# Merging the kernel's semaphores: one PE event counter, per-bank copy counters, and shared setup, V-load and store counters

A Trainium2 kernel in Tile, reviewed for correctness before it was run.

## The reference

~~~python
import numpy as np
def setup_inputs():
    batch, n_heads, seq, head_dim = 8, 12, 1024, 64
    return {
        "attn_weights": np.random.randn(batch, n_heads, seq, seq).astype(np.float32),
        "v": np.random.randn(batch, n_heads, seq, head_dim).astype(np.float32),
    }
def reference(attn_weights: np.ndarray, v: np.ndarray) -> np.ndarray:
    return np.einsum('bhqs,bhsd->bhqd', attn_weights, v).astype(np.float32)
import numpy as _np_drawn
_drawn = setup_inputs
def setup_inputs():
    _np_drawn.random.seed(5946337)
    return _drawn()
~~~

## The kernel before

This version passed the check below.

~~~python
from contextlib import ExitStack
import concourse.bass as bass
import concourse.tile as tile
from concourse import bass_utils, mybir
from concourse.bass import ds, ts
from concourse._compat import with_exitstack
@with_exitstack
def kernel_body(
    ctx: ExitStack,
    tc: tile.TileContext,
    attn_weights: bass.AP,
    v: bass.AP,
    out: bass.AP,
):
    nc = tc.nc
    fp32 = mybir.dt.float32
    bf16 = mybir.dt.bfloat16
    PE, DVE, ACT = (getattr(mybir.EngineType, x) for x in ("PE", "DVE", "Activation"))
    B, H, Q, S = attn_weights.shape
    D = v.shape[-1]
    NH = B * H
    P = 128
    VH = 4
    VP = P // VH
    G = Q // VP // 2
    GH = G // 2
    HP = P // 2
    KW = S // (2 * P)
    SB = S // P
    V8 = 2 * VH
    VB = S // (P // V8) // SB
    VR = 32
    NV = NH // VH
    NU = 2 * NV
    HELD_FROM = NV - 8
    BY_SYNC = NV - 4
    NO = 8 + 2
    V_SLOT = 4
    V_AT_ONCE = 4
    V_LOADS = {2: 2, **{q: V_AT_ONCE for q in range(V_AT_ONCE, NV, V_AT_ONCE)}}
    HALVED = NU - 2
    TOGETHER = 8
    BURSTS = {8: ((0, 8),), 16: ((8, 2), (10, 6))}
    ENDS = [2 * q + 2 for q in BURSTS] + [HALVED]
    WHOLE = [n - m for m, n in zip([0] + ENDS, ENDS)]
    def slot(q):
        return q % NO
    attn_q = attn_weights.rearrange("b (hq four) (p r) s -> (b hq) (four p) (r s)", four=VH, p=VP)
    out_q = out.rearrange("b (hq four) (p r) d -> (b hq) (four p) (r d)", four=VH, p=VP)
    out_h = out.rearrange("b h q d -> (b h) q d")
    def out_n(q, fours):
        return out_h[ds(q * VH, fours * VH)].rearrange(
            "(n four) (p r) d -> (four p) n (r d)", four=VH, p=VP
        )
    v_h = v.rearrange("b h q d -> (b h) q d")
    def v_n(q, fours):
        return v_h[ds(q * VH, fours * VH)].rearrange(
            "(n eight) (p r) d -> (eight p) n (r d)", eight=V8, p=P // V8
        )
    def on_dve(g):
        return g % 8 in (0, 2, 4, 5, 7)
    def count_of(g):
        return sum(on_dve(x) == on_dve(g) for x in range(g + 1))
    PER_DVE = sum(on_dve(g) for g in range(G))
    PER_ACT = G - PER_DVE
    sem = tc.alloc_semaphore
    sb = lambda name, shape, dt: nc.alloc_sbuf_tensor(name, shape, dt).ap()
    ident = sb("ident", [P, P], fp32)
    spread = sb("spread", [P, V8, P + VB - 1], bf16)
    abf = [sb(f"abf{i}", [P, G, S], bf16) for i in range(2)]
    at = sb("at", [P, G, KW, P, 2], bf16)
    vr = sb("vr", [P, V_AT_ONCE // 2, VB, SB * D], bf16)
    vbf = sb("vbf", [P, SB, VH, D], bf16)
    ot = sb("ot", [P, GH, P], fp32)
    osb = sb("osb", [P, NO, 2 * G, D], fp32)
    v32 = osb[:, V_SLOT].rearrange("p r d -> p (r d)")
    v_first = v_n(0, 2)[:, 0].rearrange("p (half x) -> p half x", half=2)
    vr_first = vr[:, 0].rearrange("p (half b) x -> p half (b x)", half=2)
    bank = [nc.alloc_psum_tensor(f"bank{i}", [P, 512], fp32).ap() for i in range(8)]
    pt = [b.rearrange("p (k j) -> p k j", k=KW) for b in bank[:4]]
    po = bank[4:6]
    px = bank[6:8]
    s_abf = [sem(f"s_abf{i}") for i in range(2)]
    s_second = {n: sem(f"s_second{n}") for n in range(HALVED, NU)}
    s_v0, s_v, s_cast = sem("s_v0"), sem("s_v"), sem("s_cast")
    s_osb = sem("s_osb")
    s_held, s_end = sem("s_held"), sem("s_end")
    s_t = {True: sem("s_t_dve"), False: sem("s_t_act")}
    s_sp, s_m = sem("s_sp"), sem("s_m")
    s_back = sem("s_back")
    s_cp = [sem(f"s_cp{g}") for g in range(G - 4)]
    s_last, s_ot, s_vbf = sem("s_last"), sem("s_ot"), sem("s_vbf")
    s_out, s_fin = sem("s_out"), sem("s_fin")
    s_const, s_vr = sem("s_const"), sem("s_vr")
    s_half, s_free = sem("s_half"), sem("s_free")
    nc.sync.dma_start(out=v32, in_=v_first[:, 0])
    with tc.tile_critical(sync_engine=mybir.EngineType.Pool, no_gpsimd_drain=True):
        pe = nc.tensor
        def transpose_g(a, g, n):
            if g >= 4:
                pe.wait_ge(s_cp[g - 4], n)
            words = a[:, g].bitcast(fp32).rearrange("p (c k) -> p k c", k=KW)
            for k in range(KW):
                last = pe.matmul(
                    out=pt[g % 4][:, k],
                    lhsT=words[:, k],
                    rhs=ident,
                    is_transpose=True,
                    start=(k == 0),
                    stop=(k == KW - 1),
                )
            last.then_inc(s_t[on_dve(g)])
        def spread_v(n, banks):
            for pair in ((0, 2), (1, 3)):
                for b in range(VB):
                    for h in pair:
                        j = n % 2 * VH + h
                        rows = ds(j * (P // V8) // VR * VR, VR)
                        last = pe.matmul(
                            out=banks[h],
                            lhsT=spread[rows, j, ds(VB - 1 - b, P)],
                            rhs=vr[rows, n // 2, b],
                            start=(b == 0),
                            stop=(b == VB - 1),
                        )
                        if b == VB - 1:
                            last.then_inc(s_sp)
        def transpose_back(parts=((0, 4, px[0]), (4, 4, px[1]))):
            for j0, jn, ps in parts:
                for j in range(jn):
                    last = pe.matmul(
                        out=ps[:, ds(j * P, P)],
                        lhsT=ot[:, j0 + j],
                        rhs=ident,
                        is_transpose=True,
                        start=(j == 0),
                        stop=(j == jn - 1),
                    )
                last.then_inc(s_back)
        def multiply(outs, h, half):
            n = 0
            for kw in range(KW):
                for par in range(2):
                    last = pe.matmul(
                        out=outs,
                        lhsT=vbf[:, 2 * kw + par, h],
                        rhs=at[:, ds(half * GH, GH), kw, ds(h * VP, VP), par],
                        start=(n == 0),
                        stop=(n == SB - 1),
                    )
                    n += 1
            return last
        def pe_unit(i, n, both, loaded, it):
            pe.wait_ge(*loaded)
            for g in range(G):
                if g == GH:
                    pe.wait_ge(s_half, n)
                transpose_g(abf[i], g, n)
            pe.wait_ge(s_ot, both)
            if i == 0:
                pe.wait_ge(s_vr, it)
                which = pe.snap((it - 1) % V_AT_ONCE)
                with pe.If(which > 1):
                    with pe.If(which > 2):
                        spread_v(3, po + px)
                    with pe.Else():
                        spread_v(2, po + px)
                with pe.Else():
                    with pe.If(which > 0):
                        spread_v(1, po + px)
                    with pe.Else():
                        spread_v(0, po + px)
                pe.wait_ge(s_vbf, it * 4)
            transpose_back()
            pe.wait_ge(s_last, both)
            for hp in range(2):
                for h in range(2):
                    for half in range(2):
                        outs = po[hp][ds(half * D, D), ds(h * GH * VP, GH * VP)]
                        last = multiply(outs, 2 * hp + h, half)
                last.then_inc(s_m)
        pe.wait_ge(s_const, 4)
        with nc.Fori(1, NV + 1, 1, engines=(PE,)) as it:
            loaded = pe.snap(it * 16)
            second = pe.snap(it * 2)
            first = pe.snap(second - 1)
            both = pe.snap(it * 4)
            pe_unit(0, first, pe.snap(both - 2), (s_abf[0], loaded), it)
            pe_unit(1, second, both, (s_abf[1], loaded), it)
        pe.wait_ge(s_ot, 2 * (NU + 1))
        transpose_back()
        def engine(dve):
            eng = nc.vector if dve else nc.scalar
            copy = nc.vector.tensor_copy if dve else nc.scalar.copy
            per = PER_DVE if dve else PER_ACT
            e = 0 if dve else 1
            def spread_copy(h, ps, count):
                eng.wait_ge(s_sp, count)
                copy(
                    out=vbf[:, :, h], in_=ps.rearrange("p (k d) -> p k d", k=SB)
                ).then_inc(s_vbf)
            def back_copy(rows, j0, jn, ps, count):
                eng.wait_ge(s_back, count)
                return copy(
                    out=rows.rearrange("p (half j) d -> p j half d", half=2)[:, ds(j0, jn)],
                    in_=ps[:, ds(0, jn * P)].rearrange("p (j half d) -> p j half d", half=2, d=D),
                )
            def rows_of(n):
                return osb[:, slot(n // 2), ds(n % 2 * G, G)]
            def back_copies(rows, count, free=None):
                if free is not None:
                    eng.wait_ge(s_free, free)
                for k in range(2):
                    last = back_copy(rows, 4 * k, 4, px[k], count + k + 1)
                last.then_inc(s_out)
            def copy_g(g, count):
                eng.wait_ge(s_t[dve], count)
                ins = copy(
                    out=at[:, g].rearrange("c k j two -> c (k j two)"),
                    in_=bank[g % 4].bitcast(bf16),
                )
                if g < G - 4:
                    ins.then_inc(s_cp[g])
                elif g == (G - 1 if dve else G - 2):
                    ins.then_inc(s_last)
            def product(count):
                eng.wait_ge(s_m, count)
                copy(
                    out=ot.rearrange("c j (h p) -> c h j p", h=VH)[:, ds(2 * e, 2)],
                    in_=po[e].rearrange("c (h j p) -> c h j p", h=2, j=GH),
                ).then_inc(s_ot)
            mine = [g for g in range(G) if on_dve(g) == dve]
            def unit(n, base, rows, free):
                of_t, of_sp, of_back, of_m = base
                for g in mine:
                    copy_g(g, of_t + (n * per + count_of(g)))
                if n % 2 == 0:
                    spread_copy(e, po[e], of_sp + (2 * n + 2 * e + 2))
                    spread_copy(2 + e, px[e], of_sp + (2 * n + 2 * e + 2))
                if not dve:
                    back_copies(rows, of_back + 2 * n, free)
                product(of_m + (2 * n + e + 1))
            un = 4
            with nc.Fori(1, NU // un + 1, 1, engines=(DVE if dve else ACT,)) as it:
                base = [eng.snap(it * (un * k) - un * k) for k in (per, 2, 2, 2)]
                if dve:
                    for n in range(un):
                        unit(n, base, None, None)
                else:
                    first = eng.snap((it * 2 - 2) % NO)
                    second = eng.snap((it * 2 - 1) % NO)
                    before = eng.snap((it * 2 + (NO - 3)) % NO)
                    free = eng.snap(it + 0)
                    for n, q in enumerate((before, first, first, second)):
                        rows = osb[:, ds(q, 1), ds((n - 1) % 2 * G, G)].rearrange(
                            "p one r d -> p (one r) d"
                        )
                        unit(n, base, rows, free if n == 1 else None)
            k = 1 - e
            back_copy(rows_of(NU - 1), 4 * k, 4, px[k], 2 * NU + k + 1).then_inc(s_fin)
        nc.vector.memset(ident, 0.0).then_inc(s_const)
        nc.vector.memset(spread, 0.0).then_inc(s_const)
        for h in range(2):
            nc.vector.memset(ot[:, :, ds(h * HP, HP)], 0.0).then_inc(s_ot)
        for half in range(2):
            part = ds(half * (SB * D * VB // 4), SB * D * VB // 4)
            last = nc.vector.tensor_copy(out=vr_first[:, 0, part], in_=v32[:, part])
        last.then_inc(s_cast)
        engine(True)
        engine(False)
        nc.scalar.wait_ge(s_held, 16 * (BY_SYNC - HELD_FROM) // 2)
        pool = nc.gpsimd
        def load_attn(n):
            pieces = [(0, G)] if n < HALVED else [(0, GH), (GH, GH)]
            for g0, gn in pieces:
                pool.dma_start(
                    out=abf[n % 2][:, ds(g0, gn)].rearrange("p g s -> p (g s)"),
                    in_=attn_q[n // 2][:, ds((n % 2 * G + g0) * S, gn * S)],
                ).then_inc(s_abf[n % 2] if g0 == 0 else s_second[n], 16)
        def load_v(q, fours):
            pool.dma_start(
                out=vr[:, ds(q % V_AT_ONCE // 2, fours // 2)].rearrange("p n b x -> p n (b x)"),
                in_=v_n(q, fours),
            ).then_inc(s_v, 16)
        def store(q, fours, eng, done):
            eng.wait_ge(s_out, 2 * (q + fours) + 1)
            at_slot = osb[:, ds(slot(q), fours)].rearrange("p n r d -> p n (r d)")
            eng.dma_start(
                out=out_n(q, fours), in_=at_slot,
                **({"single_packet": True} if eng is pool and fours == 2 else {}),
            ).then_inc(done, 16)
        def store_2(q):
            store(q, 2, pool, s_held)
        load_attn(0)
        pool.dma_start(out=vr_first[:, 1], in_=v_first[:, 1]).then_inc(s_v0, 16)
        load_attn(1)
        tc.wait_critical_data_deps()
        pool.wait_ge(s_const, 2)
        pool.affine_select(
            out=ident,
            in_=ident,
            compare_op=mybir.AluOpType.not_equal,
            fill=1.0,
            base=0,
            pattern=[[-1, P]],
            channel_multiplier=1,
        ).then_inc(s_const)
        pool.wait_ge(s_const, 3)
        pool.affine_select(
            out=spread,
            in_=spread,
            compare_op=mybir.AluOpType.not_equal,
            fill=1.0,
            base=VB - 1,
            pattern=[[-P, V8], [-1, P + VB - 1]],
            channel_multiplier=VB,
        ).then_inc(s_const)
        for n in range(NU - 2):
            q, i = n // 2, n % 2
            if i == 0 and q + 1 in V_LOADS:
                pool.wait_ge(s_sp, 4 * (q + 1))
                load_v(q + 1, V_LOADS[q + 1])
            pool.wait_ge(s_t[True], (n + 1) * PER_DVE)
            load_attn(n + 2)
            if i == 0 and q % TOGETHER == 0 and 0 < q <= HELD_FROM:
                for q0, fours in BURSTS[q]:
                    store(q0, fours, pool, s_osb)
        for q in range(HELD_FROM, BY_SYNC, 2):
            store_2(q)
        pool.drain()
        nc.sync.sem_inc(s_free, NO // 2)
        nc.sync.sem_inc(s_half, WHOLE[0])
        nc.sync.wait_ge(s_cast, 1)
        nc.sync.wait_ge(s_v0, 16)
        nc.sync.sem_inc(s_vr, 2)
        for k in range(1, NV // 2):
            stored = 2 * (k - 1)
            if stored in BURSTS:
                done = list(BURSTS).index(stored)
                nc.sync.wait_ge(s_osb, 16 * sum(len(BURSTS[x]) for x in BURSTS if x <= stored))
                nc.sync.sem_inc(s_free, TOGETHER // 2)
                nc.sync.sem_inc(s_half, WHOLE[done + 1])
            if 2 * k in V_LOADS:
                nc.sync.wait_ge(s_v, 16 * (1 + list(V_LOADS).index(2 * k)))
                nc.sync.sem_inc(s_vr, V_LOADS[2 * k])
        for n in range(HALVED, NU):
            nc.sync.wait_ge(s_second[n], 16)
            nc.sync.sem_inc(s_half)
        nc.sync.wait_ge(s_osb, 16 * sum(len(x) for x in BURSTS.values()))
        store(NV - 4, 2, nc.sync, s_end)
        store(NV - 2, 1, nc.sync, s_end)
        nc.sync.wait_ge(s_fin, 2)
        nc.sync.wait_ge(s_out, NU)
        nc.sync.dma_start(
            out=out_q[NV - 1], in_=osb[:, slot(NV - 1)].rearrange("p r d -> p (r d)")
        ).then_inc(s_end, 16)
        landed = nc.scalar.alloc_register("landed")
        nc.scalar.reg_mov(landed, 16 * 3)
    tc.keep_in_program_order(nc.scalar.wait_ge(s_end, nc.scalar.snap(landed)))
    tc.keep_in_program_order(nc.scalar.sem_inc(s_end, 1))
_INS = ['attn_weights', 'v']
_OUTS = [((8, 12, 1024, 64), 'float32')]
def kernel(**inputs):
    import numpy as _np
    import concourse.bacc as _bacc
    import concourse.tile as _tile
    from concourse import mybir as _mybir
    from concourse.bass_utils import run_bass_kernel_spmd as _run
    nc = _bacc.Bacc("TRN2", target_bir_lowering=False, num_devices=1)
    arrays, args = {}, []
    for name in _INS:
        a = _np.ascontiguousarray(inputs[name])
        if a.dtype.kind in "iu":
            a = a.astype(_np.int64)
        arrays[f"in_{name}_dram"] = a
        args.append(nc.dram_tensor(f"in_{name}_dram", a.shape, _mybir.dt.from_np(a.dtype), kind="ExternalInput").ap())
    for i, (shape, dtype) in enumerate(_OUTS):
        dt = _mybir.dt.from_np(_np.dtype(dtype))
        args.append(nc.dram_tensor(f"out_{i}_dram", shape, dt, kind="ExternalOutput").ap())
    with _tile.TileContext(nc) as tc:
        kernel_body(tc, *args)
    r = _run(nc, [arrays], core_ids=[0])
    got = tuple(r.results[0][f"out_{i}_dram"] for i in range(len(_OUTS)))
    return got[0]
~~~

## The change

The change cuts the number of semaphores in a hand-synchronised attention-weights × V kernel. Every PE group (transposes, V spreads, back-transposes, products) now increments one counter, `s_pe`, and consumers compute the event number they need with `event` and `back_event`. PSUM bank reuse is tracked by four `s_bank` counters instead of one semaphore per group. Setup signals, V loads, held stores and slot-free signals are folded into `s_ot`, `s_vr`, `s_v`, `s_osb`, `s_vbf` and `s_half`, with the waits offset to match.

~~~diff
--- before.py
+++ after.py
@@ -58,12 +58,8 @@
             "(n eight) (p r) d -> (eight p) n (r d)", eight=V8, p=P // V8
         )
     def on_dve(g):
         return g % 8 in (0, 2, 4, 5, 7)
-    def count_of(g):
-        return sum(on_dve(x) == on_dve(g) for x in range(g + 1))
-    PER_DVE = sum(on_dve(g) for g in range(G))
-    PER_ACT = G - PER_DVE
     sem = tc.alloc_semaphore
     sb = lambda name, shape, dt: nc.alloc_sbuf_tensor(name, shape, dt).ap()
     ident = sb("ident", [P, P], fp32)
     spread = sb("spread", [P, V8, P + VB - 1], bf16)
@@ -80,26 +76,28 @@
     pt = [b.rearrange("p (k j) -> p k j", k=KW) for b in bank[:4]]
     po = bank[4:6]
     px = bank[6:8]
     s_abf = [sem(f"s_abf{i}") for i in range(2)]
-    s_second = {n: sem(f"s_second{n}") for n in range(HALVED, NU)}
-    s_v0, s_v, s_cast = sem("s_v0"), sem("s_v"), sem("s_cast")
-    s_osb = sem("s_osb")
-    s_held, s_end = sem("s_held"), sem("s_end")
-    s_t = {True: sem("s_t_dve"), False: sem("s_t_act")}
-    s_sp, s_m = sem("s_sp"), sem("s_m")
-    s_back = sem("s_back")
-    s_cp = [sem(f"s_cp{g}") for g in range(G - 4)]
-    s_last, s_ot, s_vbf = sem("s_last"), sem("s_ot"), sem("s_vbf")
-    s_out, s_fin = sem("s_out"), sem("s_fin")
-    s_const, s_vr = sem("s_const"), sem("s_vr")
-    s_half, s_free = sem("s_half"), sem("s_free")
+    s_v, s_osb, s_end, s_second = sem("s_v"), sem("s_osb"), sem("s_end"), sem("s_second")
+    s_bank = [sem(f"s_bank{b}") for b in range(4)]
+    s_ot, s_vbf, s_out = sem("s_ot"), sem("s_vbf"), sem("s_out")
+    s_pe = sem("s_pe")
+    s_vr, s_half = sem("s_vr"), sem("s_half")
+    EV_BACK = (G + VH, 2 * G + VH + 4)
+    EV_UNIT = (0, G + VH + 4)
+    EV = 2 * (G + 4) + VH
+    def event(n, at):
+        return n // 2 * EV + EV_UNIT[n % 2] + at
+    def back_event(n, at):
+        return n // 2 * EV + EV_BACK[n % 2] + at
+    def second_of(n):
+        return (s_v, 16 * (2 + len(V_LOADS))) if n == HALVED else (s_second, 16)
     nc.sync.dma_start(out=v32, in_=v_first[:, 0])
     with tc.tile_critical(sync_engine=mybir.EngineType.Pool, no_gpsimd_drain=True):
         pe = nc.tensor
-        def transpose_g(a, g, n):
+        def transpose_g(a, g, copied):
             if g >= 4:
-                pe.wait_ge(s_cp[g - 4], n)
+                pe.wait_ge(s_bank[g % 4], copied[g // 4 - 1])
             words = a[:, g].bitcast(fp32).rearrange("p (c k) -> p k c", k=KW)
             for k in range(KW):
                 last = pe.matmul(
                     out=pt[g % 4][:, k],
@@ -108,9 +106,9 @@
                     is_transpose=True,
                     start=(k == 0),
                     stop=(k == KW - 1),
                 )
-            last.then_inc(s_t[on_dve(g)])
+            last.then_inc(s_pe)
         def spread_v(n, banks):
             for pair in ((0, 2), (1, 3)):
                 for b in range(VB):
                     for h in pair:
@@ -123,9 +121,9 @@
                             start=(b == 0),
                             stop=(b == VB - 1),
                         )
                         if b == VB - 1:
-                            last.then_inc(s_sp)
+                            last.then_inc(s_pe)
         def transpose_back(parts=((0, 4, px[0]), (4, 4, px[1]))):
             for j0, jn, ps in parts:
                 for j in range(jn):
                     last = pe.matmul(
@@ -135,9 +133,9 @@
                         is_transpose=True,
                         start=(j == 0),
                         stop=(j == jn - 1),
                     )
-                last.then_inc(s_back)
+                last.then_inc(s_pe)
         def multiply(outs, h, half):
             n = 0
             for kw in range(KW):
                 for par in range(2):
@@ -149,17 +147,17 @@
                         stop=(n == SB - 1),
                     )
                     n += 1
             return last
-        def pe_unit(i, n, both, loaded, it):
+        def pe_unit(i, n, both, loaded, it, copied):
             pe.wait_ge(*loaded)
             for g in range(G):
                 if g == GH:
                     pe.wait_ge(s_half, n)
-                transpose_g(abf[i], g, n)
+                transpose_g(abf[i], g, copied)
             pe.wait_ge(s_ot, both)
             if i == 0:
-                pe.wait_ge(s_vr, it)
+                pe.wait_ge(s_vr, pe.snap(it + 2))
                 which = pe.snap((it - 1) % V_AT_ONCE)
                 with pe.If(which > 1):
                     with pe.If(which > 2):
                         spread_v(3, po + px)
@@ -171,113 +169,109 @@
                     with pe.Else():
                         spread_v(0, po + px)
                 pe.wait_ge(s_vbf, it * 4)
             transpose_back()
-            pe.wait_ge(s_last, both)
+            for b in range(4):
+                pe.wait_ge(s_bank[b], copied[3])
             for hp in range(2):
                 for h in range(2):
                     for half in range(2):
                         outs = po[hp][ds(half * D, D), ds(h * GH * VP, GH * VP)]
                         last = multiply(outs, 2 * hp + h, half)
-                last.then_inc(s_m)
-        pe.wait_ge(s_const, 4)
+                last.then_inc(s_pe)
+        pe.wait_ge(s_vr, 3)
         with nc.Fori(1, NV + 1, 1, engines=(PE,)) as it:
             loaded = pe.snap(it * 16)
             second = pe.snap(it * 2)
             first = pe.snap(second - 1)
             both = pe.snap(it * 4)
-            pe_unit(0, first, pe.snap(both - 2), (s_abf[0], loaded), it)
-            pe_unit(1, second, both, (s_abf[1], loaded), it)
-        pe.wait_ge(s_ot, 2 * (NU + 1))
+            copies = [pe.snap(it * 8 - 8 + k) for k in range(1, 9)]
+            pe_unit(0, first, both, (s_abf[0], loaded), it, copies[:4])
+            pe_unit(1, second, pe.snap(both + 2), (s_abf[1], loaded), it, copies[4:])
+        pe.wait_ge(s_ot, 2 * (NU + 2))
         transpose_back()
         def engine(dve):
             eng = nc.vector if dve else nc.scalar
             copy = nc.vector.tensor_copy if dve else nc.scalar.copy
-            per = PER_DVE if dve else PER_ACT
             e = 0 if dve else 1
             def spread_copy(h, ps, count):
-                eng.wait_ge(s_sp, count)
+                eng.wait_ge(s_pe, count)
                 copy(
                     out=vbf[:, :, h], in_=ps.rearrange("p (k d) -> p k d", k=SB)
                 ).then_inc(s_vbf)
             def back_copy(rows, j0, jn, ps, count):
-                eng.wait_ge(s_back, count)
+                eng.wait_ge(s_pe, count)
                 return copy(
                     out=rows.rearrange("p (half j) d -> p j half d", half=2)[:, ds(j0, jn)],
                     in_=ps[:, ds(0, jn * P)].rearrange("p (j half d) -> p j half d", half=2, d=D),
                 )
             def rows_of(n):
                 return osb[:, slot(n // 2), ds(n % 2 * G, G)]
             def back_copies(rows, count, free=None):
                 if free is not None:
-                    eng.wait_ge(s_free, free)
+                    eng.wait_ge(s_half, free)
                 for k in range(2):
                     last = back_copy(rows, 4 * k, 4, px[k], count + k + 1)
                 last.then_inc(s_out)
             def copy_g(g, count):
-                eng.wait_ge(s_t[dve], count)
-                ins = copy(
+                eng.wait_ge(s_pe, count)
+                copy(
                     out=at[:, g].rearrange("c k j two -> c (k j two)"),
                     in_=bank[g % 4].bitcast(bf16),
-                )
-                if g < G - 4:
-                    ins.then_inc(s_cp[g])
-                elif g == (G - 1 if dve else G - 2):
-                    ins.then_inc(s_last)
+                ).then_inc(s_bank[g % 4])
             def product(count):
-                eng.wait_ge(s_m, count)
+                eng.wait_ge(s_pe, count)
                 copy(
                     out=ot.rearrange("c j (h p) -> c h j p", h=VH)[:, ds(2 * e, 2)],
                     in_=po[e].rearrange("c (h j p) -> c h j p", h=2, j=GH),
                 ).then_inc(s_ot)
             mine = [g for g in range(G) if on_dve(g) == dve]
             def unit(n, base, rows, free):
-                of_t, of_sp, of_back, of_m = base
                 for g in mine:
-                    copy_g(g, of_t + (n * per + count_of(g)))
+                    copy_g(g, base + event(n, g + 1))
                 if n % 2 == 0:
-                    spread_copy(e, po[e], of_sp + (2 * n + 2 * e + 2))
-                    spread_copy(2 + e, px[e], of_sp + (2 * n + 2 * e + 2))
+                    spread_copy(e, po[e], base + event(n, G + 2 * e + 2))
+                    spread_copy(2 + e, px[e], base + event(n, G + 2 * e + 2))
                 if not dve:
-                    back_copies(rows, of_back + 2 * n, free)
-                product(of_m + (2 * n + e + 1))
+                    back_copies(rows, base + back_event(n, 0), free)
+                product(base + back_event(n, 2 + e + 1))
             un = 4
             with nc.Fori(1, NU // un + 1, 1, engines=(DVE if dve else ACT,)) as it:
-                base = [eng.snap(it * (un * k) - un * k) for k in (per, 2, 2, 2)]
+                base = eng.snap(it * (un // 2 * EV) - un // 2 * EV)
                 if dve:
                     for n in range(un):
                         unit(n, base, None, None)
                 else:
                     first = eng.snap((it * 2 - 2) % NO)
                     second = eng.snap((it * 2 - 1) % NO)
                     before = eng.snap((it * 2 + (NO - 3)) % NO)
-                    free = eng.snap(it + 0)
+                    free = eng.snap(it * 4 - 2)
                     for n, q in enumerate((before, first, first, second)):
                         rows = osb[:, ds(q, 1), ds((n - 1) % 2 * G, G)].rearrange(
                             "p one r d -> p (one r) d"
                         )
                         unit(n, base, rows, free if n == 1 else None)
             k = 1 - e
-            back_copy(rows_of(NU - 1), 4 * k, 4, px[k], 2 * NU + k + 1).then_inc(s_fin)
-        nc.vector.memset(ident, 0.0).then_inc(s_const)
-        nc.vector.memset(spread, 0.0).then_inc(s_const)
+            back_copy(rows_of(NU - 1), 4 * k, 4, px[k], NU // 2 * EV + k + 1).then_inc(s_vbf)
+        nc.vector.memset(ident, 0.0).then_inc(s_ot)
+        nc.vector.memset(spread, 0.0).then_inc(s_ot)
         for h in range(2):
             nc.vector.memset(ot[:, :, ds(h * HP, HP)], 0.0).then_inc(s_ot)
         for half in range(2):
             part = ds(half * (SB * D * VB // 4), SB * D * VB // 4)
             last = nc.vector.tensor_copy(out=vr_first[:, 0, part], in_=v32[:, part])
-        last.then_inc(s_cast)
+        last.then_inc(s_vr)
         engine(True)
         engine(False)
-        nc.scalar.wait_ge(s_held, 16 * (BY_SYNC - HELD_FROM) // 2)
+        nc.scalar.wait_ge(s_osb, 16 * (sum(len(x) for x in BURSTS.values()) + (BY_SYNC - HELD_FROM) // 2))
         pool = nc.gpsimd
         def load_attn(n):
             pieces = [(0, G)] if n < HALVED else [(0, GH), (GH, GH)]
             for g0, gn in pieces:
                 pool.dma_start(
                     out=abf[n % 2][:, ds(g0, gn)].rearrange("p g s -> p (g s)"),
                     in_=attn_q[n // 2][:, ds((n % 2 * G + g0) * S, gn * S)],
-                ).then_inc(s_abf[n % 2] if g0 == 0 else s_second[n], 16)
+                ).then_inc(s_abf[n % 2] if g0 == 0 else second_of(n)[0], 16)
         def load_v(q, fours):
             pool.dma_start(
                 out=vr[:, ds(q % V_AT_ONCE // 2, fours // 2)].rearrange("p n b x -> p n (b x)"),
                 in_=v_n(q, fours),
@@ -289,68 +283,66 @@
                 out=out_n(q, fours), in_=at_slot,
                 **({"single_packet": True} if eng is pool and fours == 2 else {}),
             ).then_inc(done, 16)
         def store_2(q):
-            store(q, 2, pool, s_held)
+            store(q, 2, pool, s_osb)
         load_attn(0)
-        pool.dma_start(out=vr_first[:, 1], in_=v_first[:, 1]).then_inc(s_v0, 16)
+        pool.dma_start(out=vr_first[:, 1], in_=v_first[:, 1]).then_inc(s_v, 16)
         load_attn(1)
         tc.wait_critical_data_deps()
-        pool.wait_ge(s_const, 2)
+        pool.wait_ge(s_ot, 2)
         pool.affine_select(
             out=ident,
             in_=ident,
             compare_op=mybir.AluOpType.not_equal,
             fill=1.0,
             base=0,
             pattern=[[-1, P]],
             channel_multiplier=1,
-        ).then_inc(s_const)
-        pool.wait_ge(s_const, 3)
+        ).then_inc(s_vr)
         pool.affine_select(
             out=spread,
             in_=spread,
             compare_op=mybir.AluOpType.not_equal,
             fill=1.0,
             base=VB - 1,
             pattern=[[-P, V8], [-1, P + VB - 1]],
             channel_multiplier=VB,
-        ).then_inc(s_const)
+        ).then_inc(s_vr)
         for n in range(NU - 2):
             q, i = n // 2, n % 2
             if i == 0 and q + 1 in V_LOADS:
-                pool.wait_ge(s_sp, 4 * (q + 1))
+                pool.wait_ge(s_pe, event(n, G + VH))
                 load_v(q + 1, V_LOADS[q + 1])
-            pool.wait_ge(s_t[True], (n + 1) * PER_DVE)
+            pool.wait_ge(s_pe, event(n, G))
             load_attn(n + 2)
             if i == 0 and q % TOGETHER == 0 and 0 < q <= HELD_FROM:
                 for q0, fours in BURSTS[q]:
                     store(q0, fours, pool, s_osb)
+        pool.wait_ge(s_osb, 16 * sum(len(x) for x in BURSTS.values()))
         for q in range(HELD_FROM, BY_SYNC, 2):
             store_2(q)
         pool.drain()
-        nc.sync.sem_inc(s_free, NO // 2)
         nc.sync.sem_inc(s_half, WHOLE[0])
-        nc.sync.wait_ge(s_cast, 1)
-        nc.sync.wait_ge(s_v0, 16)
-        nc.sync.sem_inc(s_vr, 2)
+        nc.sync.wait_ge(s_vr, 3)
+        nc.sync.wait_ge(s_v, 16)
+        nc.sync.sem_inc(s_vr, 1)
         for k in range(1, NV // 2):
             stored = 2 * (k - 1)
             if stored in BURSTS:
                 done = list(BURSTS).index(stored)
                 nc.sync.wait_ge(s_osb, 16 * sum(len(BURSTS[x]) for x in BURSTS if x <= stored))
-                nc.sync.sem_inc(s_free, TOGETHER // 2)
                 nc.sync.sem_inc(s_half, WHOLE[done + 1])
             if 2 * k in V_LOADS:
-                nc.sync.wait_ge(s_v, 16 * (1 + list(V_LOADS).index(2 * k)))
+                nc.sync.wait_ge(s_v, 16 * (2 + list(V_LOADS).index(2 * k)))
                 nc.sync.sem_inc(s_vr, V_LOADS[2 * k])
         for n in range(HALVED, NU):
-            nc.sync.wait_ge(s_second[n], 16)
+            nc.sync.wait_ge(*second_of(n))
             nc.sync.sem_inc(s_half)
         nc.sync.wait_ge(s_osb, 16 * sum(len(x) for x in BURSTS.values()))
         store(NV - 4, 2, nc.sync, s_end)
         store(NV - 2, 1, nc.sync, s_end)
-        nc.sync.wait_ge(s_fin, 2)
+        nc.sync.wait_ge(s_vbf, NV * VH + 2)
         nc.sync.wait_ge(s_out, NU)
         nc.sync.dma_start(
             out=out_q[NV - 1], in_=osb[:, slot(NV - 1)].rearrange("p r d -> p (r d)")
         ).then_inc(s_end, 16)
~~~

## The check

The check is the build for the chip, then a run in the instruction-level simulator with its race detector on. The run must end, and the outputs must be finite and agree with the reference within bounds. The ways it can end:

A. it passes
B. a data race: two accesses to the same memory (SBUF, PSUM or DRAM) that nothing orders, a PSUM bank conflict among them
C. a semaphore race: a wait that different increments can meet, or an increment or clear that is not ordered with a wait and can change what the wait sees
D. deadlock or hang: instructions wait on each other for ever, whether the build finds the cycle, the simulator stops, or the run times out
E. NaN or inf turns up in an output or on the way
F. wrong values: finite, but they differ from the reference by more than the check allows
G. a read of memory that was never written or still holds another tile's data, or an access out of bounds
H. the build refuses the kernel: no space, an operand or instruction that the hardware rules do not allow, or a check of the builder such as low-precision accumulation
I. the chip stops the program with an error

## The review, before the run

Constants: G=16, VH=4, NV=24, NU=48, EV=44, WHOLE=[18,16,12], V_LOADS={2:2, 4:4, 8:4, 12:4, 16:4, 20:4}.

**s_vr and the first V block (least trusted).** `vr_first` splits `vr[:, 0]` into b=0..3 and b=4..7.
- The DVE cast writes the first half. `pool.dma_start(out=vr_first[:, 1], ...).then_inc(s_v, 16)` writes the second half on all partitions.
- Three setup increments reach `s_vr`: one from the cast and two from the `affine_select`s. Sync then runs `wait_ge(s_vr, 3)`, `wait_ge(s_v, 16)` and `sem_inc(s_vr, 1)`, which makes 4.
- PE waits `pe.wait_ge(s_vr, pe.snap(it + 2))`. At it=2 that is 4, which lies behind the DMA. At it=1 it is 3, which the setup alone meets and which `pe.wait_ge(s_vr, 3)` has already passed before the loop.
- At it=1, `spread_v(0)` reads `vr[rows, 0, b]` for b=0..7 on partitions 0..63, so it reads the DMA's half.
- The old code waited for 1, and the only source of that was a sync increment placed after `s_v0`.

No other path orders this DMA before that read:
- `s_abf[0]` belongs to `load_attn(0)`, which is issued before the V DMA.
- `s_half` gets its 18 before sync waits on `s_v`.
- `s_ot` ≥ 4 covers only the memsets.
- The Pool `affine_select`s follow the DMA's issue, not its completion. The Trainium skill's "DMA: Bandwidth & Descriptors" says only the full completion count shows that the data has landed.

The DMA write and the PE read are therefore unordered. In practice the sixteen transposes probably give the 1 MiB load time to land, so values may look right. The ordering is still missing, and a race detector should report it.

**s_pe.** Only PE increments it, in program order.
- Unit 0: transposes 1..16, spreads 17..20, back 21..22, products 23..24.
- Unit 1: transposes 25..40, back 41..42, products 43..44.
- `EV_UNIT=(0,24)` and `EV_BACK=(20,40)` match. DVE waits 18 for banks po0/px0 and ACT waits 20 for po1/px1, matching the pair order (0,2),(1,3).
- `base` advances 88 per four units. The tail is 1056+1 and 1056+2. Safe.

**s_bank.** There are four increments per bank per unit.
- g=4..7 wait for 8·it−7, and the later groups for the next values. All four banks reach `copied[3]` before the multiply.
- Banks 1 to 3 alternate between ACT and DVE, but each copy follows a PE transpose that waited for the previous copy, so the increments are ordered. Safe.

**s_ot.** Four memsets, then two products per unit. The waits are 4·it, 4·it+2 and finally 100 = 4+96. Pool's wait for 2 covers the `ident` and `spread` memsets, which DVE issues first. Safe.

**s_half as slot-free.** ACT waits 4·it−2. it=5 needs 18, it=6 needs 22 (first burst, 34), it=9 needs 34, and it=10..12 need 38..46 (second burst, 46). This matches the old thresholds 5, 9 and 13. No cycle: the second burst needs `s_out` ≥ 33, which unit 32 at it=9 supplies.

**s_v.** Second half of the first V block 16, six loads to 112, second piece of unit 46 to 128. `load_v(2)` waits for event 64, behind it=2's proper wait, so sharing the counter is ordered. Unit 47 uses `s_second`. Safe.

**s_osb.** Bursts give 48. Pool waits for that before the two held stores, and ACT waits for 80. Safe.

**s_vbf.** 96 in the loop plus 2 at the end. The final copies come after the last back-transpose. Safe.

**Buffer reuse.** `load_attn(n+2)` waits for `event(n, G)`, after all sixteen transposes of the unit. `at` and `vbf` are rewritten only behind later PE events. Safe.

**Dropped Pool wait between the two `affine_select`s.** They touch different tensors. Safe.

Numerics, shapes and dtypes are unchanged.

A lenient detector that credits every increment already seen could miss the fault. A strict one might instead complain about the sync increment running beside PE's wait on `s_vr`.

Chances: A 10%, B 76%, C 8%, D 1%, E 1%, F 1%, G 2%, H 1%, I 0%.
Forecast: B.

## The result

The version failed with a data race.

~~~text
RaceCondition: Single-core race (core 0)
READ(vr) without proper synchronization with prior op WRITE(vr) that updates s_v to 16, but this READ only waited on s_v >= 0. The prior op is SDMA packets on SWDGE queue 0 (qPoolDynamic) engines 0,1,2,3,4,5,6,7,8,9,10,11,12,13,14,15 (#1 on engine 0).
Prior Instruction I-936 :  PL DMACopy out=[dt.bfloat16@vr_set+2048:[[8192, 128], [1, 2048]]] in=[dt.float32@in_v_dram_set+2048:[[4096, 128], [1, 2048]]] queue=qPoolDynamic mode=Copy oob_is_err=True cce_op=AluOpType.bypass single_packet=False ant_dge_precooked=False  update:S[s_v]+=16
Current Instruction I-280 :  PE Matmult out=[dt.float32@bank4_set:[[512, 128], [1, 512]]] in=[dt.bfloat16@vr_set+2048:[[8192, 32], [1, 512]], dt.bfloat16@spread_set+3:[[1080, 32], [1, 128]]] start_tensor_calc=False stop_tensor_calc=False tile_size=(32, 128) tile_position=(0, 0) 
~~~

## The repair

A later version passed the same check. Against the failing version:

~~~diff
--- before.py
+++ after.py
@@ -156,7 +156,7 @@
                 transpose_g(abf[i], g, copied)
             pe.wait_ge(s_ot, both)
             if i == 0:
-                pe.wait_ge(s_vr, pe.snap(it + 2))
+                pe.wait_ge(s_vr, pe.snap(it + 3))
                 which = pe.snap((it - 1) % V_AT_ONCE)
                 with pe.If(which > 1):
                     with pe.If(which > 2):
@@ -325,7 +325,7 @@
         nc.sync.sem_inc(s_half, WHOLE[0])
         nc.sync.wait_ge(s_vr, 3)
         nc.sync.wait_ge(s_v, 16)
-        nc.sync.sem_inc(s_vr, 1)
+        nc.sync.sem_inc(s_vr, 2)
         for k in range(1, NV // 2):
             stored = 2 * (k - 1)
             if stored in BURSTS:
~~~

## Which parts matter

Each of these was run through the same check:

- only the part of the repair at lines 159 to 159 (from `pe.wait_ge(s_vr, pe.snap(it + 2))`) of the failing version: deadlocked ("DeadlockException: Deadlock detected! / simulate(): machine quiescent with 9 timeline(s) still parked — deadlock: /   core 0 I-1069: parked on SemWait { wait: SyncWait { sync_type: semaphore, id: 102, ant_name: Some("s_v"), wait_mode: sem_ge_imm, wait_value: Some(32), wait_reg: None }, receive_overhead_ns: 0 }")
- only the part of the repair at lines 328 to 328 (from `nc.sync.sem_inc(s_vr, 1)`) of the failing version: failed with a data race, as before

## Why

**The fault.** `s_vr` now carries two things. Three setup increments reach it: `last.then_inc(s_vr)` on the DVE cast and one on each `affine_select`. Sync then runs:
- `nc.sync.wait_ge(s_vr, 3)`
- `nc.sync.wait_ge(s_v, 16)`
- `nc.sync.sem_inc(s_vr, 1)`

Of these four increments, only sync's says that the V DMA into `vr_first[:, 1]` has landed. PE waits `pe.wait_ge(s_vr, pe.snap(it + 2))`, which is 3 at it=1. The setup alone gives 3, and `pe.wait_ge(s_vr, 3)` before the loop has already waited for it. The first spread therefore has no wait that depends on the DMA. Before the change PE waited for 1, and the first increments came from sync after `s_v0`.

**The message.** One `vr` row holds 8192 elements, and each b takes 512.
- `vr_set+2048` with a 512 run is b=4 of the first half of `vr`.
- `spread_set+3` is `VB - 1 - b` = 3 with j=0, so the matmul is in `spread_v(0)` and writes `banks[0]`, which is bank4.
- b=0..3 come from the DVE cast, which the setup count covers. b=4 is the first block that the DMA writes, at the `vr_set+2048` of the message.

`spread_v(0)` runs at it=1, 5, 9 and so on. At it=2 PE waits for 4, which cannot be reached without sync's increment, so from then on PE stands behind `s_v` ≥ 16. The reported read, which "only waited on s_v >= 0", is thus at it=1.

**The repair.** Both lines are needed.
- `it + 3` makes the first wait 4, which only sync's increment after `s_v` ≥ 16 can satisfy.
- `sem_inc(s_vr, 2)` brings the total to 5, because one block of V serves it=1 and it=2, whose waits are now 4 and 5. The later loads raise the total to 7, 11 and so on, and the waits at it=3, 4 are 6, 7.

This cures the fault: the read now waits for the write's completion count.

**The parts, as run.** With only the wait changed, the kernel deadlocked.
- In code order, PE at it=2 waits for `s_vr` ≥ 5 before its spread, while the total is 3+1=4.
- Pool, at n=2, waits `pool.wait_ge(s_pe, event(n, G + VH))`, event 64, which is the last spread of it=2. `load_v(2, ...)` comes only after that.
- Sync, at k=1, waits for `s_v` ≥ 16·2=32 before it adds the next 2 to `s_vr`, and that 32 needs `load_v(2, ...)`.

So PE waits for sync, sync for Pool's load and Pool for PE. The message shows the wait on `s_v` with value 32.

With only the increment changed, the run still raced. The it=1 wait is still 3. By count, it=3 would also wait for 5, which is then reached before the next V load. The run does not show that later point separately.

The repair leaves the other merges (`s_pe`, `s_bank`, `s_half`, `s_osb`, `s_vbf`) untouched, and the repaired kernel passes, so they did not cause this failure.

**Not settled.** The failing run stopped at the race, so whether the values it would have produced were wrong is not shown.

## On a chip

It could do harm on a chip: PE could read `vr` bytes that the DMA has not yet written, so the V spread at it=1 could be wrong. This rests on the code, which has no wait between the two, and on the Trainium skill's "DMA: Bandwidth & Descriptors", by which only the full completion count means the data has landed; whether the DMA would be late in practice is not shown.

## The review in hindsight

The review was right in letter and cause. The deciding step was to put it=1 into the wait: "at it=1, `spread_v(0)` reads `vr[rows, 0, b]` for b=0..7 on partitions 0..63, so it reads the DMA's half", against a wait of 3 that "the setup alone meets". It then closed the other routes from the DMA to PE (`s_abf[0]`, `s_half`, `s_ot`, the Pool issue order), which turned a suspicion into a finding.

One remark had no support: "In practice the sixteen transposes probably give the 1 MiB load time to land". Nothing shown times the DMA against the transposes, and the V DMA is issued behind `load_attn(0)` on the same queue. The forecast did not depend on it. The 8% for C, on sync's increment beside PE's wait, was not borne out: the repaired version keeps that pattern and passes.

## What to carry to other kernels

When setup signals are merged into a semaphore that also counts data arrivals, put the first trip's number into the wait and ask which increments alone can reach it. If the setup increments suffice, the wait no longer orders the data.
When an offset in such a wait changes, recount the producer's total too: here the corrected wait without the matching increment deadlocked, and the increment without the wait still raced.
For an engine that reads what a DMA writes, the DMA's issue order alone is no substitute for a completion count.
